# A change to a kernel

A Trainium2 kernel in raw Bass. Each change is traced through the code before it is run; then its result is given, and at the end why.

## The inputs

From the reference program:

~~~python
D_MODEL = 1024
BATCH = 1
SEQ = 256
DEPTH = 1
D_MIX = D_MODEL
D_CONV = D_MIX // 2
CONV_GROUPS = 8
D_GLA = D_MIX - D_CONV
GLA_HEADS = 4
HEAD_V = D_GLA // GLA_HEADS
HEAD_K = HEAD_V // 2
D_GLA_K = GLA_HEADS * HEAD_K
GATE_RANK = 16
GATE_NORMALIZER = 16.0
CHUNK = 64
D_FF = 2816
CONV_WIDTH = 3
EPS = 1e-6
SPLIT_SIZES = (D_CONV, D_CONV, D_CONV,
               D_GLA_K, D_GLA_K, D_GLA, D_GLA,
               GATE_RANK, GATE_RANK)
D_IN = sum(SPLIT_SIZES)
QBLK = 128
P_DIM = 256
MLA_HEADS = 8
Q_LORA = 256
KV_LORA = 128
NOPE_D = 64
ROPE_D = 32
V_D = 64
ROPE_THETA = 10000.0
ML_HEADS = 4
ML_HD = 128
ML_W = ML_HEADS * ML_HD
CONV_K = 4
MIX_W = MLA_HEADS * V_D + ML_W
IN_W = Q_LORA + KV_LORA + ROPE_D + ML_W + ML_W + ML_HEADS + ML_HEADS
N_GROUPS = 4
EXPERTS_PER_GROUP = 8
N_EXPERTS = N_GROUPS * EXPERTS_PER_GROUP
TOP_K = 2
D_EXPERT = 256
MOE_BLK = 128
_drawn_inputs = setup_inputs
def setup_inputs(seed=0):
    out = dict(first_inputs(seed))
    for name, value in second_inputs(seed + 1).items():
        if name != "x":
            out[name + "_2"] = value
    return out
def setup_inputs(seed=0):
    import zlib
    import numpy as np
    out = dict(_drawn_inputs(seed))
    spreads = {}
    factors = {'gate_bias_fwd': 2.871,
     'gate_bias_bwd': 2.804,
     'q_norm_g_2': 8.0,
     'kv_norm_g_2': 7.984,
     'conv_b_2': 3.882,
     'b_igate_2': 64.0,
     'mh_norm_g_2': 13.791,
     'ml_skip_2': 24.863,
     'b_router_group_2': 64.0,
     'b_router_expert_2': 42.057,
     'norm_ple_g_2': 64.0,
     'norm_ffn_g_2': 6.189}
    for name, (base, spread) in spreads.items():
        noise = np.random.default_rng([zlib.crc32(name.encode()), seed]).standard_normal(out[name].shape)
        drawn = base * np.exp(spread * noise) if base else spread * noise
        out[name] = jnp.asarray(drawn.astype(out[name].dtype))
    for name, factor in factors.items():
        out[name] = (out[name] * factor).astype(out[name].dtype)
    return out
~~~

## The kernel

This version passes the check below. Parts that the changes do not touch are left out, as marked.

~~~python
from contextlib import ExitStack
import numpy as np
import concourse.bass as bass
from concourse import mybir
F32 = mybir.dt.float32
F32R = mybir.dt.float32r
BF16 = mybir.dt.bfloat16
I32 = mybir.dt.int32
ALU = mybir.AluOpType
ACT = mybir.ActivationFunctionType
AX = mybir.AxisListType.X
P = 128
SEQ = 256
TB = SEQ // P
D = 1024
KD = D // P
EPS = 1e-6
# ... lines 18 to 34 left out
N_EXP, N_GRP, EPG, F_EXP = 32, 4, 8, 256
COLS = 4
CAP = P // COLS
NGRP8 = N_EXP // COLS
MAXR = SEQ // CAP
UPC, DNC = 4, 2
CPG = UPC + DNC
NCHUNK = NGRP8 * CPG
# ... lines 43 to 50 left out
def build(nc, a, out):
    with ExitStack() as ctx:
        sems = {}
        STEPS = {
# ... lines 55 to 63 left out
                         ("exp_ready", 4), ("gc_ready", 2), ("kot_ready", 2), ("gb_ready", 2),
                         ("osq_ready", 1), ("ostd_ready", 1), ("sgo_ready", 2), ("uc_ready", 3)),
            "act_mix2": (("am_ready", 1), ("cs_ready", 1), ("cstd_ready", 1), ("gln_ready", 1), ("xm_ready", 2), ("ct_high", 1), ("gi_ready", 1), ("lat_high", 3),
                         ("tap2_ready", 2), ("sz_ready", 1), ("csq_ready", 2), ("krope_spread", 2), ("tap2_late", 2), ("sz_late", 1),
# ... lines 68 to 74 stand in the diff
                         ("gates_ready", 1), ("split_high", 1), ("split_low", 1), ("ct_low", 1), ("lat_low", 3), ("conv2_done", 2), ("ucol_ready", 1),
                         ("conv2_late", 2), ("qr_ready", 2), ("qr_late", 2),
                         ("max_ready", 6), ("x_half", 1)),
            "landed_root": (("q0_landed", 16), ("uq_landed", 32)),
            "landed_root2": (("q1_landed", 16), ("wqk_landed", 16), ("wm_landed", 16)),
            "pool_root": (("q_low", 1),),
# ... lines 81 to 87 stand in the diff
        for group, steps in STEPS.items():
            base = 0
            for step, count in steps:
                shared[step] = (group, base)
                base += count
        def at(name, n):
            return n + shared[name][1] if name in shared else n
        def sig(name):
            name = shared[name][0] if name in shared else name
            if name not in sems:
                sems[name] = ctx.enter_context(nc.semaphore(name))
            return sems[name]
# ... lines 100 to 102 left out
        x_tok = sb("x_tok", [P, TB, D])
        hh_at = -(-nc.sbuf_base // 32) * 32
        hh = sb("hh", [P, 2 * TB * D])
        hn = hh[:, 0:TB * D].rearrange("p (b d) -> p b d", b=TB)
        hT = hh[:, TB * D:2 * TB * D].rearrange("p (k t) -> p k t", k=KD)
# ... lines 108 to 112 left out
        junk = sb("junk", [P, D])
        gbc_at = -(-nc.sbuf_base // 32) * 32
        gbc = sb("gbc", [P, D])
# ... lines 116 to 121 left out
        epsc = sb("epsc", [P, 1])
        prow = sb("prow", [P, P])
        par = sb("par", [P, P])
        stat = sb("stat", [P, 64])
# ... lines 126 to 170 left out
        on = tmp
# ... lines 172 to 206 left out
        PTOK = off[0] - 512
# ... lines 208 to 294 left out
        TEMP = off[0]
# ... lines 296 to 302 left out
        g4 = [v3(take(8), 2) for _ in range(4)]
        sm = [take(2) for _ in range(12)]
        first_raw = small[:, 46:47].bitcast(I32)
# ... lines 306 to 322 left out
        Yl = [rounded(f"slots_low{half}", arena_at, word, 512) for half, word in enumerate((PTOK, TEMP))]
# ... lines 324 to 391 left out
        OUT_SUMS = (34, 36, 35, 37, 44)
# ... lines 393 to 416 left out
        def _(sp):
# ... lines 418 to 505 left out
            sp.wait_ge(sig("rounds_ready"), 1)
            for n in range(RING, NITEM):
# ... lines 508 to 518 left out
                elif n == NCHUNK:
                    sp.dma_start(ring(n)[:, 0:UNIT // 2], w_moe[NGRP8 - 1, CPG - 1][:, 0:UNIT // 2]).then_inc(sig("last_landed"), 16)
# ... lines 521 to 529 left out
            for b, half, name, count in ((0, 1, "out_half", 1), (0, 0, "out_half", 2), (1, 0, "out_ready", 1), (1, 1, "out_half", 3)):
                sp.wait_ge(sig(name), count)
                o = slice(512 * half, 512 * half + 512)
                sp.dma_start(out[0, b * P:(b + 1) * P, o], hn[:, b, o]).then_inc(sig("stored"), 16)
            sp.wait_ge(sig("stored"), 64)
        @block.gpsimd
        def _(pool):
# ... lines 537 to 539 left out
            pool.memset(epsc[:], EPS).then_inc(sig("cleared"), 1)
# ... lines 541 to 558 left out
            pool.tensor_tensor(piece(panel_hl(0)[1], 0, 0), piece(panel(0), 0, 0),
                               piece(panel_hl(0)[0], 0, 0).bitcast(F32), ALU.subtract).then_inc(sig("q_low"), 1)
# ... lines 561 to 600 left out
            pool.tensor_tensor(last_dn[1][0], DN[0][:, 0], last_dn[0][0].bitcast(F32), ALU.subtract).then_inc(sig("last_low"), 1)
# ... lines 602 to 610 left out
            def lower_wo(n):
# ... lines 612 to 614 left out
                pool.tensor_tensor(wo_low[h][o], PAN[4 + h][o], wo_part(h, q).bitcast(F32), ALU.subtract).then_inc(sig("dense_rest"), 1)
# ... lines 616 to 628 left out
            lower_wo(7)
            pool.wait_ge(sig("y2_late"), at("y2_late", 1))
            pool.memset(Yp.bitcast(F32), 0.0).then_inc(sig("step_clear"), 1)
            pool.wait_ge(sig("step_clear"), 1)
# ... lines 633 to 638 stand in the diff
                pool.tensor_scalar(stat[:, 16 + b:17 + b], stat[:, 16 + b:17 + b], EPS, None, ALU.add).then_inc(sig("step_clear"), 1)
                pool.wait_ge(sig("step_clear"), 4 + b)
                pool.tensor_tensor(stat[:, 18 + b:19 + b], stat[:, 16 + b:17 + b], minus_half, ALU.pow).then_inc(sig("rple_ready"), 1)
            for b in range(TB):
                pool.wait_ge(sig("sum_ready"), b + 1)
                pool.tensor_tensor(stat[:, 22 + b:23 + b], small[:, 38 + b:39 + b], minus_half, ALU.pow).then_inc(sig("ms_ready"), 1)
        @block.scalar
        def _(act):
            def link(ins, count=[0]):
                count[0] += 1
                ins.then_inc(sig("act_chain"), 1)
                act.wait_ge(sig("act_chain"), count[0])
            act.dma_start(prow[0:NROW, :], a["rows"]).then_inc(sig("rows_landed"), 16)
            act.dma_start(frow3, a["conv_ffn"][0].rearrange("t (r c) -> r t c", c=P)).then_inc(sig("frow_landed"), 16)
            def norm(r, halves=range(TB)):
                for b in halves:
                    if r == 0:
# ... lines 656 to 667 stand in the diff
                    if h == 0:
                        act.wait_ge(sig("y_done"), n + 1)
                    else:
                        act.wait_ge(sig("yg_ready"), 2 * n + 1)
                    act.activation(junk[:, 512 * h:512 * h + 512], ps[:, 4 + 2 * b + h, :], ACT.Square, scale=D ** -0.5,
                                   accum_out=stat[:, 60 + h:61 + h]).then_inc(sig("ysq_ready"), 1)
# ... lines 674 to 678 left out
                act.activation(stat[:, 42 + 4 * r + b:43 + 4 * r + b], stat[:, 40 + 4 * r + b:41 + 4 * r + b], ACT.Sqrt,
                               bias=stat[:, 61:62]).then_inc(sig("ystd_ready"), 1)
                c = 4 * (r + 1) + b
                for h in range(2):
                    act.wait_ge(sig("xh_ready"), 2 * n + h + 1)
                    act.activation(junk[:, 512 * h:512 * h + 512], x_tok[:, b, 512 * h:512 * h + 512], ACT.Square, scale=D ** -0.5,
                                   accum_out=stat[:, 62 + h:63 + h]).then_inc(sig("xhsq_ready"), 1)
                act.wait_ge(sig("xms_ready"), n + 1)
                act.wait_ge(sig("xhsq_ready"), 2 * n + 2)
                act.activation(stat[:, c + 2:c + 3], stat[:, c:c + 1], ACT.Sqrt, bias=stat[:, 63:64]).then_inc(sig("std_ready"), 1)
                act.wait_ge(sig("rstd_ready"), n + 1)
                act.mul(hn[:, b, 512:D], x_tok[:, b, 512:D], stat[:, c + 2:c + 3]).then_inc(sig("hn_half"), 1)
# ... lines 691 to 696 left out
            act.activation(small[:, 47:48], epsc[:], ACT.Sqrt).then_inc(sig("table_ready"), 1)
# ... lines 698 to 718 left out
            act.wait_ge(sig("z_ready"), at("z_ready", 2))
            link(act.activation(t1, zz, ACT.Abs))
            link(act.activation(t1, t1, ACT.Exp, scale=-1.0))
            act.activation(t1, t1, ACT.Ln, bias=1.0).then_inc(sig("ln_ready"), 1)
# ... lines 723 to 728 left out
            act.wait_ge(sig("cum_ready"), at("cum_ready", 1))
            act.activation(E1, cum, ACT.Exp, scale=1.0 / 16).then_inc(sig("exp_ready"), 1)
            act.activation(E2, cum, ACT.Exp, scale=-1.0 / 16).then_inc(sig("exp_ready"), 1)
            act.activation(dec, tot, ACT.Exp, scale=1.0 / 16).then_inc(sig("exp_ready"), 1)
            act.wait_ge(sig("rest_ready"), 1)
            act.activation(tmp, tmp, ACT.Exp, scale=1.0 / 16).then_inc(sig("exp_ready"), 1)
# ... lines 735 to 748 left out
            act.activation(osq, ps[:, 6:8, :], ACT.Square).then_inc(sig("osq_ready"), 1)
# ... lines 750 to 752 left out
            act.activation(stat[:, 28:36], stat[:, 20:28], ACT.Sqrt, scale=1.0 / P, bias=epsc[:]).then_inc(sig("ostd_ready"), 1)
# ... lines 754 to 757 left out
            act.activation(small[:, 45:46], epsc[:], ACT.Sqrt).then_inc(sig("table_ready"), 1)
            act.dma_start(gbc[:], a["norm_mix_post"][0:1, :].broadcast_to([P, D])).then_inc(sig("gbc_landed"), 16)
# ... lines 760 to 773 left out
            for b in range(TB):
                hand_over(0, b)
                if b == 1:
                    act.dma_start(gbc[:], a["norm_ffn_post"][0:1, :].broadcast_to([P, D])).then_inc(sig("gbc_landed"), 16)
# ... lines 778 to 780 left out
            def copy_up(n, b, c0, c1):
                act.wait_ge(sig("u_done"), at("u_done", n))
                act.copy(junk[:, 512 * b + c0 * P:512 * b + c1 * P], ps[:, 5 if b and not c0 else 4, c0 * P:c1 * P]).then_inc(sig("uc_ready"), 1)
# ... lines 784 to 791 left out
            def conv_mlp(p, q, h, more=True):
# ... lines 793 to 798 left out
                for g, c in ((0, cgt[q]), (1, cvt[q])):
                    for i in range(2):
                        w = cwp[q][:, 6 * g + 3 * i + 1:6 * g + 3 * i + 2]
                        act.activation(c[:, i, :], ps[:, 2 * q + i, 256 * g:256 * g + 256], ACT.Copy,
                                       scale=w).then_inc(sig("centre_done"), 1)
# ... lines 804 to 825 left out
            for i in range(2):
                act.wait_ge(sig("up_used"), p * 4 + 2 * i + 2)
                for g, c in ((0, cgt[0]), (1, cvt[0])):
                    w = cwp[0][:, 6 * g + 3 * i + 1:6 * g + 3 * i + 2]
                    act.activation(c[:, i, :], ps[:, i, 256 * g:256 * g + 256], ACT.Copy, scale=w).then_inc(sig("centre_done"), 1)
# ... lines 831 to 836 left out
            act.activation(small[:, 46:47], epsc[:], ACT.Sqrt).then_inc(sig("table_ready"), 1)
# ... lines 838 to 855 left out
            for b in range(TB):
                act.wait_ge(sig("gz_ready"), at("gz_ready", b + 1))
                for n, o in ((QL, 0), (KVL, QL)):
                    c = 48 + 2 * b + (o > 0)
                    link(act.activation(mqT[:, 0, 0:n], ps[:, 2 + b, o:o + n], ACT.Square, scale=float(n) ** -0.5,
                                        accum_out=stat[:, c:c + 1]))
            act.activation(stat[:, 48:52], stat[:, 48:52], ACT.Sqrt, bias=epsc[:]).then_inc(sig("cstd_ready"), 1)
# ... lines 863 to 924 left out
            act.activation(ufl, ufl, ACT.Exp, scale=-1.0).then_inc(sig("floor_ready"), 1)
# ... lines 926 to 950 left out
            act.activation(small[:, 8:9], epsc[:], ACT.Sqrt).then_inc(sig("table_ready"), 1)
# ... lines 952 to 955 left out
            act.activation(mstd, mstd, ACT.Sqrt, bias=epsc[:]).then_inc(sig("mstd_ready"), 1)
            for b in range(TB):
                act.wait_ge(sig("ym_ready"), at("ym_ready", b + 1))
# ... lines 959 to 962 left out
            for half in range(2):
                act.copy(ps[:, 4 + half, :], x_tok[:, 0, 512 * half:512 * half + 512]).then_inc(sig("acc_first"), 1)
# ... lines 965 to 967 left out
            act.mul(x_tok[:, 0, :], x_tok[:, 0, :], stat[:, 14:15]).then_inc(sig("xs_ready"), 1)
            norm(3, (1,))
            act.wait_ge(sig("hT_done"), 4 * 3 + 4)
            for k in range(4, KD):
                act.activation(hT[:, k, P:SEQ], ps[:, 3, (k - 4) * P:(k - 3) * P], ACT.Copy, scale=par_c("norm_ffn_g_2", k)).then_inc(sig("h_last"), 1)
            act.activation(small[:, 8:9], epsc[:], ACT.Exp).then_inc(sig("table_ready"), 1)
            act.wait_ge(sig("acc_set"), 1)
            act.wait_ge(sig("rffn_ready"), 2)
            act.mul(x_tok[:, 1, :], x_tok[:, 1, :], stat[:, 15:16]).then_inc(sig("xs_ready"), 1)
            act.wait_ge(sig("msub_ready"), at("msub_ready", 1))
            act.activation(sm[4], sm[4], ACT.Exp).then_inc(sig("rt_exp"), 1)
            act.wait_ge(sig("gsub_ready"), at("gsub_ready", 1))
            act.activation(g4[1], g4[1], ACT.Exp).then_inc(sig("rt_exp"), 1)
            act.wait_ge(sig("first_count"), at("first_count", 1))
            for name in ("sg_ready", "ypa_ready", "ypb_ready", "aT_ready"):
                act.sem_inc(sig(name), 1)
# ... lines 984 to 992 left out
            begun = 0
            for g in range(NGRP8):
# ... lines 995 to 997 left out
                if g == 0:
                    act.wait_ge(sig("rounds_ready"), 1)
                if g + 1 < NGRP8:
                    begun = act.value_load(rint[0:1, 8 + g:9 + g], min_val=1, max_val=NGRP8 * MAXR)
            def last_weight():
                act.wait_ge(sig("moe_done"), 2)
                act.dma_start(gbc[:], a["final_norm_g_2"].rearrange("(a n) -> a n", a=1).broadcast_to([P, D])).then_inc(sig("gbc_landed"), 16)
# ... lines 1005 to 1012 left out
            def turned_ple(j):
                b, h = divmod(j, 2)
                act.wait_ge(sig("hT_done"), 4 * 4 + TURN_ORDER.index(j) + 1)
                for k in range(4):
                    last = act.activation(hT[:, 4 * h + k, b * P:(b + 1) * P], ps[:, TURN_BANK[j], k * P:(k + 1) * P], ACT.Copy,
                                          scale=par_c("norm_ple_g_2", 4 * h + k))
# ... lines 1019 to 1027 left out
            def gated(n):
# ... lines 1029 to 1031 left out
                act.activation(sgate[:, b, lo:hi], ps[:, bank, 0:hi - lo], ACT.Sigmoid, scale=stat[:, 18 + b:19 + b]).then_inc(sig("sgate_ready"), 1)
            def squared(n):
                b, lo, hi, _ = OUT_PARTS[n]
                act.wait_ge(sig("xo_ready"), n + 1)
                squares = (junk[:], hh[:, TB * D:TB * D + D])[b]
                act.activation(squares[:, lo:hi], x_tok[:, b, lo:hi], ACT.Square, scale=D ** -0.5,
                               accum_out=small[:, OUT_SUMS[n]:OUT_SUMS[n] + 1]).then_inc(sig("xsq_ready"), 1)
            def squares_ple(b):
# ... lines 1040 to 1042 left out
                act.activation((junk[:], hn[:, 0, :])[b], x_tok[:, b, :], ACT.Square, scale=D ** -0.5,
                               accum_out=stat[:, 16 + b:17 + b]).then_inc(sig("std_ready"), 1)
            def scaled(b, half):
# ... lines 1046 to 1048 left out
                act.activation(hn[o], hn[o], ACT.Copy, scale=stat[:, 22 + b:23 + b]).then_inc(sig("out_half"), 1)
# ... lines 1050 to 1052 left out
            act.copy(x_tok[:, 1, 0:512], ps[:, 6, :]).then_inc(sig("xs_ready"), 1)
# ... lines 1054 to 1066 left out
            act.activation(small[:, 42:43], epsc[:], ACT.Sigmoid).then_inc(sig("table_ready"), 1)
# ... lines 1068 to 1081 left out
        def _(dve):
            def link(ins, count=[0]):
                count[0] += 1
                ins.then_inc(sig("dve_chain"), 1)
                dve.wait_ge(sig("dve_chain"), count[0])
            def normed(b):
                std = stat[:, 2 + b:3 + b]
                dve.wait_ge(sig("std_ready"), b + 1)
                link(dve.reciprocal(std, std))
# ... lines 1091 to 1096 stand in the diff
                b, h = divmod(j, 2)
                dve.wait_ge(sig("hT_done"), j + 1)
                dve.tensor_tensor(hT[:, 4 * h:4 * h + 4, b * P:(b + 1) * P], ps[:, j, :].rearrange("p (k t) -> p k t", k=4),
                                  par_c("norm_mix_pre", 4 * h, 4).unsqueeze(2).broadcast_to([P, 4, P]),
# ... lines 1101 to 1115 left out
            def hand_over(r, gain):
                dve.wait_ge(sig("gbc_landed"), 16 * (r + 1))
                for b in range(TB):
                    n = 2 * r + b
                    dve.wait_ge(sig("y_done"), n + 1)
                    for h in (1, 0):
                        if h == 0:
                            dve.wait_ge(sig("ysq_ready"), 2 * n + 1)
                            dve.tensor_scalar(stat[:, 40 + 4 * r + b:41 + 4 * r + b], stat[:, 60:61], EPS, None,
                                              ALU.add).then_inc(sig("yms_ready"), 1)
                        dve.tensor_tensor(hn[:, b, 512 * h:512 * h + 512], ps[:, 4 + 2 * b + h, :], gbc[:, 512 * h:512 * h + 512],
# ... lines 1127 to 1129 left out
                    ry = stat[:, 42 + 4 * r + b:43 + 4 * r + b]
# ... lines 1131 to 1133 left out
                    for h in range(2):
                        o = (slice(None), b, slice(512 * h, 512 * h + 512))
                        dve.scalar_tensor_tensor(x_tok[o], hn[o], ry, x_tok[o], ALU.mult, ALU.add).then_inc(sig("xh_ready"), 1)
                    dve.wait_ge(sig("xh_ready"), 2 * n + 2)
                    dve.sem_inc(sig("x_ready"), 1)
                    c = 4 * (r + 1) + b
                    dve.wait_ge(sig("xhsq_ready"), 2 * n + 1)
                    dve.tensor_scalar(stat[:, c:c + 1], stat[:, 62:63], EPS, None, ALU.add).then_inc(sig("xms_ready"), 1)
                    dve.wait_ge(sig("std_ready"), 2 * (r + 1) + b + 1)
                    dve.reciprocal(stat[:, c + 2:c + 3], stat[:, c + 2:c + 3]).then_inc(sig("rstd_ready"), 1)
                    dve.wait_ge(sig("rstd_ready"), n + 1)
                    if n == 2:
                        dve.tensor_scalar(hn[:, 0, 0:256], x_tok[:, 0, 0:256], stat[:, c + 2:c + 3], None,
                                          ALU.mult).then_inc(sig("hn_first"), 1)
                        dve.tensor_scalar(hn[:, 0, 256:512], x_tok[:, 0, 256:512], stat[:, c + 2:c + 3], None,
                                          ALU.mult).then_inc(sig("hn_ready"), 1)
                        turn_out(r + 1, gain, 0)
                    else:
                        dve.tensor_scalar(hn[:, b, 0:512], x_tok[:, b, 0:512], stat[:, c + 2:c + 3], None,
# ... lines 1153 to 1161 left out
            def lower_h(j):
# ... lines 1163 to 1165 left out
                dve.tensor_tensor(hT_hl[1][o], hT[o], hT_hl[0][o].bitcast(F32), ALU.subtract).then_inc(sig("hT_low"), 1)
            for j in range(4):
# ... lines 1168 to 1170 left out
                dve.tensor_tensor(h1[1][o], hT[o], h1[0][o].bitcast(F32), ALU.subtract).then_inc(sig("h1_low"), 1)
            def remainder(n, chunks=range(4)):
                for c in chunks:
                    dve.wait_ge(sig("dense_high"), 4 * n + c + 1)
                    dve.tensor_tensor(piece(panel_hl(n)[1], n, c), piece(panel(n), n, c),
                                      piece(panel_hl(n)[0], n, c).bitcast(F32), ALU.subtract).then_inc(sig("dense_low"), 1)
            dve.wait_ge(sig("q_low"), 1)
            dve.sem_inc(sig("dense_low"), 1)
            remainder(0, (1, 2, 3))
            dve.wait_ge(sig("turned_par"), at("turned_par", 1))
            for t in range(3):
                dve.tensor_copy(cw.rearrange("p (r g i t) -> p t g r i", g=2, i=2, t=3)[:, t],
                                ps[:, 7, 128 + 44 * t:172 + 44 * t].rearrange("p (g r i) -> p g r i", g=2, i=2)) \
                   .then_inc(sig("params_out"), 1)
            dve.wait_ge(sig("params_out"), at("params_out", 3))
            remainder(1)
            for d, name in enumerate(("gate_bias_fwd", "gate_bias_bwd")):
                dve.wait_ge(sig("pre_done"), at("pre_done", d + 1))
                dve.tensor_tensor(v3(zz[:, d, :], 2), v3(ps[:, 4 + d, :], 2),
                                  par_c(name, 0, 2).unsqueeze(2).broadcast_to([P, 2, SEQ]), ALU.add).then_inc(sig("z_ready"), 1)
            dve.wait_ge(sig("z_ready"), at("z_ready", 2))
# ... lines 1192 to 1200 left out
            dve.tensor_tensor(v3(tmp[:, 0, :], 8), totf[:, 0:8].unsqueeze(2).broadcast_to([P, 8, CH]),
                              v3(cum[:, 0, :], 8), ALU.subtract).then_inc(sig("rest_half"), 1)
            link(dve.tensor_tensor(tmp[:, 1, :], cum[:, 1, :], la[:, 1, :], ALU.subtract))
            dve.tensor_tensor(v3(cum[:, 1, :], 8), totf[:, 8:16].unsqueeze(2).broadcast_to([P, 8, CH]),
                              v3(tmp[:, 1, :], 8), ALU.subtract).then_inc(sig("cum_ready"), 1)
            dve.wait_ge(sig("rest_half"), at("rest_half", 1))
            dve.sem_inc(sig("rest_ready"), 1)
# ... lines 1208 to 1210 left out
            for s, (dst, src, e) in enumerate(((q_in, qT, E1), (k_in, kT, E2), (k_out, kT, tmp))):
                dve.wait_ge(sig("exp_ready"), at("exp_ready", (1, 2, 4)[s]))
                for d in range(2):
                    dve.tensor_tensor(dst[:, d, :], src, e[:, d, :], ALU.mult).then_inc(sig("qk_ready"), 1)
            remainder(3)
            dve.wait_ge(sig("mask_cut"), 4)
            for g in range(4):
# ... lines 1218 to 1221 left out
                dve.tensor_tensor(PT[:, b, hh_:4:2, :], tmpP[:, :, 0, :], tmpP[:, :, 1, :],
                                  ALU.add).then_inc(sig("PT_ready"), 1)
                dve.wait_ge(sig("PT_ready"), at("PT_ready", g + 1))
# ... lines 1225 to 1232 left out
            for k in range(3):
# ... lines 1234 to 1245 left out
                dve.sem_inc(sig("S_ready"), 1)
# ... lines 1247 to 1264 left out
            dve.tensor_reduce(stat[:, 20:28], v3(osq.rearrange("p a t -> p (a t)"), 8), AX, ALU.add).then_inc(sig("oms_ready"), 1)
            dve.wait_ge(sig("y1_high"), 1)
            dve.tensor_tensor(y1[1][:, 0:4, :], yT[:, 0:4, :], y1[0][:, 0:4, :].bitcast(F32), ALU.subtract).then_inc(sig("y1_low"), 1)
# ... lines 1268 to 1280 left out
            for b in range(TB):
                o = (slice(None), slice(4, 8), slice(b * P, b * P + P))
                dve.wait_ge(sig("y1_high"), b + 2)
                dve.tensor_tensor(y1[1][o], yT[o], y1[0][o].bitcast(F32), ALU.subtract).then_inc(sig("y1_low"), 1)
            remainder(7, (2, 3))
            def split_up(p, q, chunks=range(4)):
                for c in chunks:
                    i, g = divmod(c, 2)
                    dve.wait_ge(sig("up_high"), p * 4 + c + 1)
                    dve.tensor_tensor(w_up_hl[1][:, c], U[q][:, :, g, i * P:(i + 1) * P],
                                      w_up_hl[0][:, c].bitcast(F32), ALU.subtract).then_inc(sig("up_low"), 1)
# ... lines 1292 to 1487 left out
            dve.sem_inc(sig("warg_all"), 1)
# ... lines 1489 to 1533 left out
            def lower_out(n, k, b, src):
                o = (slice(None), slice(k, k + 4), slice(b * P, b * P + P))
                dve.wait_ge(sig("y1_high"), 3 + n + 1)
                dve.tensor_tensor(h1[1][o], src, h1[0][o].bitcast(F32), ALU.subtract).then_inc(sig("y1_low"), 1)
# ... lines 1538 to 1558 left out
            dve.sem_inc(sig("mvar_ready"), 1)
# ... lines 1560 to 1562 left out
            for b in range(TB):
                for h in range(M_HEADS):
                    v = hmt[:, b, h * P:(h + 1) * P]
                    dve.tensor_scalar(v, v, mmv[:, 2 * h + b, 0:1], mstd[:, 2 * h + b:2 * h + b + 1],
                                      ALU.subtract, ALU.mult).then_inc(sig("hmn_ready"), 1)
            dve.wait_ge(sig("gates_folded"), 3)
            for b in range(TB):
# ... lines 1570 to 1574 left out
                dve.tensor_tensor(y, y, xcT[:, :, b * P:(b + 1) * P], ALU.add).then_inc(sig("ym_ready"), 1)
            dve.wait_ge(sig("ym_ready"), at("ym_ready", 2))
# ... lines 1577 to 1585 left out
            def residual(b):
                dve.wait_ge(sig(("y2_done", "y2_late")[b]), at(("y2_done", "y2_late")[b], 1))
                dve.tensor_tensor(x_tok[:, b, :], x_tok[:, b, :],
                                  ps[:, 4 + 2 * b:6 + 2 * b, :].rearrange("p a b -> p (a b)"), ALU.add).then_inc(sig("x_ready"), 1)
            def residual_half(half):
# ... lines 1591 to 1593 left out
                dve.tensor_tensor(x_tok[:, 1, o], x_tok[:, 1, o], ps[:, 6 + half, :], ALU.add).then_inc(sig(("x_half", "x_ready")[half]), 1)
            def rooted(b):
                dve.wait_ge(sig("std_ready"), 2 * 3 + b + 1)
                dve.reciprocal(stat[:, 14 + b:15 + b], stat[:, 14 + b:15 + b]).then_inc(sig("rffn_ready"), 1)
            io32 = iot0[:, 0:N_EXP].unsqueeze(1).broadcast_to([P, 2, N_EXP])
            em = e32[0]
            def wide(t, n):
                return t.unsqueeze(2).broadcast_to([P, 2, n])
            def across(t):
                return t.unsqueeze(1).broadcast_to([P, N_GRP, N_GRP])
            def along(t):
                return t.unsqueeze(2).broadcast_to([P, N_GRP, N_GRP])
            def compared(b):
                dve.wait_ge(sig("rffn_ready"), b + 1)
                dve.wait_ge(sig("logits_done"), at("logits_done", b + 1))
                link(dve.scalar_tensor_tensor(Lg[:, b, :], ps[:, b, 0:36], stat[:, 14 + b:15 + b], brt, ALU.mult, ALU.add))
                link(dve.tensor_tensor(gdiff[b], across(Lg[:, b, 0:N_GRP]), along(Lg[:, b, 0:N_GRP]), ALU.subtract))
            def selected(b):
                link(dve.tensor_tensor(gdiff[b], gdiff[b], ties, ALU.is_gt))
                link(dve.tensor_reduce(g4[2][:, b, :], gdiff[b], AX, ALU.max))
                link(dve.scalar_tensor_tensor(em[:, b, :].rearrange("p (g e) -> p g e", g=N_GRP),
                                              g4[2][:, b, :].unsqueeze(2).broadcast_to([P, N_GRP, EPG]), NEG,
                                              Lg[:, b, N_GRP:36].rearrange("p (g e) -> p g e", g=N_GRP), ALU.mult, ALU.add))
# ... lines 1617 to 1620 left out
                dve.tensor_tensor(chosen2[:, :, b, :], io32, wide(at8[:, b, 0:2], N_EXP), ALU.is_equal).then_inc(sig("sel_ready"), 1)
# ... lines 1622 to 1624 left out
            for name in ("hot_ready", "ohw_ready", "xga_ready", "xgb_ready", "a_ready", "sc_ready"):
                dve.sem_inc(sig(name), 1)
            rooted(0)
            link(dve.tensor_tensor(ties, across(iot[:, 0:N_GRP]), along(iot[:, 0:N_GRP]), ALU.is_lt))
# ... lines 1629 to 1638 left out
            gl_ = Lg[:, :, 0:N_GRP]
            dve.wait_ge(sig("sel_ready"), at("sel_ready", 2))
# ... lines 1641 to 1643 left out
            dve.tensor_scalar(first_raw, rcnt[:, 0:1], 1.0, float(CAP - 1), ALU.max, ALU.add).then_inc(sig("first_raw"), 1)
# ... lines 1645 to 1655 left out
            def lower_slots(half, n):
                bank, name = ((3, "ypa_ready"), (2, "ypb_ready"))[half]
                dve.wait_ge(sig(name), n + 1)
                dve.tensor_tensor(Yl[half], ps[:, bank, :], Yp[:, half, :].bitcast(F32), ALU.subtract).then_inc(sig("yl_ready"), 1)
# ... lines 1660 to 1668 stand in the diff
                        dve.wait_ge(sig("hot_ready"), n + g + 2)
                        dve.wait_ge(sig("oht_done"), n + 1)
                        dve.tensor_tensor(ohw4, hot4, wt, ALU.mult).then_inc(sig("ohw_ready"), 1)
# ... lines 1672 to 1675 left out
                if g < NGRP8 - 1:
                    lower_slots(0, n)
                choose(n + g + 1, n + 1, g, iot[:, bass.ds(r * CAP + CAP, CAP)])
                dve.wait_ge(sig("oht_done"), n + 2)
                dve.tensor_reduce(gslot, ps[:, 0, 0:256], AX, ALU.add).then_inc(sig("gslot_ready"), 1)
                dve.wait_ge(sig("gslot_ready"), n + 1)
                dve.wait_ge(sig("sg_ready"), n + 2)
# ... lines 1683 to 1698 stand in the diff
            link(dve.tensor_reduce(sm[5], g4[1], AX, ALU.add))
            link(dve.scalar_tensor_tensor(sm[5], sm[4], 1.0, sm[5], ALU.add, ALU.mult))
            link(dve.reciprocal(sm[6], sm[5]))
            link(dve.tensor_tensor(sm[7], sm[6], sm[4], ALU.mult))
            link(dve.tensor_tensor(e32[1], chosen2[:, 0], wide(sm[6], N_EXP), ALU.mult))
            link(dve.tensor_tensor(e32[2], chosen2[:, 1], wide(sm[7], N_EXP), ALU.mult))
            link(dve.tensor_tensor(WK, e32[1], e32[2], ALU.add))
            link(dve.tensor_reduce(rtab[:, 0:8], v3(rgt, 8), AX, ALU.add))
            link(dve.tensor_tensor_scan(rtab[:, 8:16], ones[:, 0:8], rtab[:, 0:8], 0.0, ALU.mult, ALU.add))
            dve.tensor_copy(rint[:, 8:16], rtab[:, 8:16]).then_inc(sig("rounds_ready"), 1)
            dve.wait_ge(sig("rounds_ready"), 1)
            dve.wait_ge(sig("step_clear"), 2)
# ... lines 1711 to 1717 stand in the diff
                        dve.tensor_copy(pw[:, b, 512 * half:512 * half + 512], ps[:, q % 2, :]).then_inc(sig("pw_ready"), 1)
                if g > 0:
                    choose(begun + g, begun, g, iot[:, 0:CAP])
                    rounds_of[g] = dve.value_load(rint[0:1, g:g + 1], min_val=1, max_val=MAXR)
                rounds = rounds_of[g]
                with dve.Fori(0, rounds) as r:
                    dve_step(begun + r, g, r)
                begun = dve.value_load(rint[0:1, 8 + g:9 + g], min_val=1, max_val=NGRP8 * MAXR)
            def lower_hp(j):
# ... lines 1727 to 1729 left out
                dve.tensor_tensor(hpT[1][o], hT[o], hpT[0][o].bitcast(F32), ALU.subtract).then_inc(sig("y1_low"), 1)
            def lower_gate(n):
# ... lines 1732 to 1734 left out
                dve.tensor_tensor(wpg_low[h][o], wpg[h][o], wpg_high[h][o].bitcast(F32), ALU.subtract).then_inc(sig("dense_rest"), 1)
# ... lines 1736 to 1742 left out
            for b in range(TB):
                dve.tensor_copy(x_tok[:, b, 512:D], ps[:, 5 + 2 * b, :]).then_inc(sig("x_ready"), 1)
            turned_ple(1)
            lower_slots(0, begun)
            turned_ple(3)
            dve.wait_ge(sig("moe_done"), 1)
            dve.tensor_copy(x_tok[:, 0, 0:512], ps[:, 4, :]).then_inc(sig("x_ready"), 1)
# ... lines 1750 to 1763 left out
            def finished(n):
# ... lines 1765 to 1768 left out
                dve.tensor_tensor(x_tok[o], x_tok[o], sgate[o], ALU.add).then_inc(sig("xo_ready"), 1)
            def weighted(n):
# ... lines 1771 to 1773 left out
                dve.tensor_tensor(hn[o], x_tok[o], gbc[:, lo:hi], ALU.mult).then_inc(sig("weight_ready"), 1)
# ... lines 1775 to 1778 left out
            dve.scalar_tensor_tensor(small[:, 38:39], small[:, 34:35], EPS, small[:, 35:36], ALU.add, ALU.add).then_inc(sig("sum_ready"), 1)
# ... lines 1780 to 1783 left out
            link(dve.scalar_tensor_tensor(small[:, 45:46], small[:, 36:37], EPS, small[:, 37:38], ALU.add, ALU.add))
# ... lines 1785 to 1789 left out
            dve.tensor_scalar(hn[:, 1, 0:512], hn[:, 1, 0:512], stat[:, 23:24], None, ALU.mult).then_inc(sig("out_ready"), 1)
        @block.tensor
        def _(pe):
# ... lines 1793 to 1860 left out
            pe.wait_ge(sig("params_out"), at("params_out", 3))
# ... lines 1862 to 1872 left out
            pe.wait_ge(sig("z_ready"), at("z_ready", 2))
            for g in range(4):
                b, hh = divmod(g, 2)
                r = 64 * hh
                pe.wait_ge(sig("qk_ready"), at("qk_ready", 4))
# ... lines 1878 to 1885 left out
            pe.wait_ge(sig("qk_ready"), at("qk_ready", 6))
# ... lines 1887 to 1894 left out
            pe.wait_ge(sig("PT_ready"), at("PT_ready", 2))
# ... lines 1896 to 1906 left out
            pe.wait_ge(sig("PT_ready"), at("PT_ready", 4))
# ... lines 1908 to 2254 left out
            def turn_hm():
                pe.wait_ge(sig("hmn_ready"), at("hmn_ready", 8))
# ... lines 2257 to 2280 left out
            def turn_x(r, b, halves=range(2)):
                for h in halves:
# ... lines 2283 to 2289 left out
                    for k in range(4):
                        last = pe.transpose(ps[:, j, k * P:(k + 1) * P], x_tok[:, b, (4 * h + k) * P:(4 * h + k + 1) * P], ident[:])
# ... lines 2292 to 2317 left out
            def set_sum(half):
                pe.wait_ge(sig("x_ready"), 6)
                return pe.matmul(ps[:, 6 + half, :], ident[:], x_tok[:, 1, 512 * half:512 * half + 512], start=True, stop=False,
                                 skip_group_check=True)
            for name, n in (("gxa_done", 1), ("gxb_done", 1), ("oht_done", 1), ("at_done", 1), ("upw_used", UPC), ("downw_used", DNC)):
                pe.sem_inc(sig(name), n)
            set_sum(0)
            set_sum(1).then_inc(sig("acc_set"), 1)
            pe.wait_ge(sig("sel_ready"), at("sel_ready", 2))
# ... lines 2327 to 2336 left out
            pe.wait_ge(sig("step_clear"), 2)
            pe.wait_ge(sig("first_raw"), at("first_raw", 1))
            def landed_chunk(n):
                pe.wait_ge(sig(f"ring{n % RING}_landed"), landings(n))
            def gather(n, g):
# ... lines 2342 to 2344 left out
                for h, name in ((0, "a"), (1, "b")):
                    pe.wait_ge(sig(f"xg{name}_ready"), n + 1)
                    for k in range(4 * h, 4 * h + 4):
                        for b in range(TB):
                            last = pe.matmul(ps[:, h, (k % 4) * P:(k % 4 + 1) * P], x_tok[:, b, k * P:(k + 1) * P], hot[:, b, :],
                                             start=(b == 0), stop=(b == 1))
                    last.then_inc(sig(f"gx{name}_done"), 1)
            def expert_up(n, g):
                pe.wait_ge(sig("yl_ready"), 2 * n + 1)
# ... lines 2354 to 2362 left out
                            last = pe.matmul(ps[CAP * c:CAP * c + CAP, 2, :], xg[:, k, CAP * c:CAP * c + CAP],
                                             up_chunk(CPG * g + j)[:, c, kk, :], start=(k == 0), stop=(k == KD - 1))
                    last.then_inc(sig("upw_used"), 1)
            def slots_back(b, half, low):
                return pe.matmul(ps[:, 4 + 2 * b + half, :], SC[:, b * P:(b + 1) * P], Yl[half] if low else Yp[:, half, :],
                                 start=False, stop=True, skip_group_check=True)
            def scatter(n, g, b):
                if g < NGRP8 - 1:
                    pe.wait_ge(sig("ypb_ready"), n + 1)
                    slots_back(b, 1, False)
                pe.wait_ge(sig("ypa_ready"), n + 1)
                slots_back(b, 0, False)
                pe.wait_ge(sig("yl_ready"), n * 2 + 2)
                if g < NGRP8 - 1:
                    slots_back(b, 1, True)
                slots_back(b, 0, True).then_inc(sig("scatter_done"), 1)
            def scatter_half(n):
# ... lines 2380 to 2383 left out
                pe.wait_ge(sig("yl_ready"), n * 2 + 1)
# ... lines 2385 to 2408 left out
            def expert_down(n, g):
                pe.wait_ge(sig("aT_ready"), n + 2)
                down_half(n, g, 0).then_inc(sig("downw_used"), 1)
                if g < NGRP8 - 1:
# ... lines 2413 to 2444 left out
            begun = 0
            for g in range(NGRP8):
                if g == NGRP8 - 1:
                    ple_product(begun)
                    scatter_half(begun)
                rounds = pe.value_load(first_raw[0:1, 0:1]) >> 5 if g == 0 else pe.value_load(rint[0:1, g:g + 1])
                with pe.Fori(0, rounds) as r:
                    pe_step(begun + r, g)
                if g == 0:
                    pe.wait_ge(sig("rounds_ready"), 1)
                begun = pe.value_load(rint[0:1, 8 + g:9 + g], min_val=1, max_val=NGRP8 * MAXR)
# ... lines 2456 to 2480 left out
            pe.wait_ge(sig("ypa_ready"), begun + 1)
# ... lines 2482 to 2485 left out
            pe.wait_ge(sig("yl_ready"), begun * 2 + 2)
# ... lines 2487 to 2542 left out
~~~

## The check

Each version is built for the chip and then run in the instruction-level simulator with its race detector on. The run must end, and the outputs must be finite and agree with the reference within bounds. A version can fail by a data race, a semaphore race, a deadlock, NaN or inf, wrong values, a read of memory that it has not written, or a refusal by the build. The simulator fills memory that was never written with NaN and refuses most reads of bytes that still belong to an earlier tile.

## Change 1, to the kernel above

~~~diff
--- before.py
+++ after.py
@@ -68,7 +68,7 @@
                          ("xc_ready", 2), ("qn_ready", 2), ("xc_late", 2), ("qn_late", 2), ("kn_ready", 4), ("v2_ready", 2), ("mq_ready", 2),
                          ("floor_ready", 1), ("raw_ready", 3), ("wexp_ready", 1), ("raw_late", 3), ("wexp_late", 3),
                          ("mv_ready", 2), ("e_ready", 6), ("pT_ready", 1), ("ple_turned", 2)),
-            "dve_mix1": (("params_out", 3), ("z_ready", 2), ("rest_half", 1), ("cum_ready", 1), ("qk_ready", 6), ("PT_ready", 4),
+            "dve_mix1": (("half_square", 1), ("params_out", 3), ("z_ready", 2), ("rest_half", 1), ("cum_ready", 1), ("qk_ready", 6), ("PT_ready", 4),
                          ("m_ready", 2), ("conv_a", 9), ("ya_ready", 1), ("oms_ready", 1), ("on_ready", 2),
                          ("yb_ready", 2)),
             "dve_mix2": (("hn_first", 1), ("hT_first", 2), ("gz_ready", 2), ("cn_ready", 4), ("gk_ready", 4), ("cT_ready", 2),
@@ -81,7 +81,7 @@
             "pool_low": (("const2", 9), ("last_low", 1)),
             "landed_late": (("xm_landed", 16), ("last_landed", 16)),
             "landed_later": (("zw_landed", 16), ("gate_landed", 16)),
-            "dve_route": (("hmn_ready", 8), ("ym_ready", 2), ("sel_ready", 2), ("first_raw", 1), ("msub_ready", 1), ("first_count", 1), ("gsub_ready", 1),
+            "dve_route": (("hmn_ready", 8), ("ym_ready", 2), ("sel_ready", 2), ("first_raw", 1), ("msub_ready", 1), ("gsub_ready", 1), ("first_count", 1),
                           ("pw_ready", 4)),
         }
         shared = {}
@@ -633,6 +633,8 @@
             pool.memset(SC.bitcast(F32), 0.0).then_inc(sig("step_clear"), 1)
             pool.wait_ge(sig("step_clear"), 2)
             pool.memset(minus_half, -0.5).then_inc(sig("step_clear"), 1)
+            pool.wait_ge(sig("rounds_ready"), 1)
+            pool.memset(Yl[1].bitcast(F32), 0.0).then_inc(sig("yl_ready"), 1)
             pool.wait_ge(sig("step_clear"), 3)
             for b in range(TB):
                 pool.wait_ge(sig("std_ready"), 2 * 4 + b + 1)
@@ -656,12 +658,15 @@
                         act.wait_ge(sig(f"x{b}_landed"), 16)
                     else:
                         act.wait_ge(sig("x_ready"), 2 * (r - 1) + b + 1)
-                    link(act.activation(junk[:], x_tok[:, b, :], ACT.Square, scale=D ** -0.5,
+                    n = 512 if r == 0 and b == 1 else D
+                    link(act.activation(junk[:, 0:n], x_tok[:, b, 0:n], ACT.Square, scale=D ** -0.5,
                                         accum_out=stat[:, 4 * r + b:4 * r + b + 1]))
                     if r == 0 and b == 0:
                         act.wait_ge(sig("cleared"), 8)
+                    if n < D:
+                        act.wait_ge(sig("half_square"), at("half_square", 1))
                     act.activation(stat[:, 4 * r + 2 + b:4 * r + 3 + b], stat[:, 4 * r + b:4 * r + b + 1], ACT.Sqrt,
-                                   bias=epsc[:]).then_inc(sig("std_ready"), 1)
+                                   bias=stat[:, 61:62] if n < D else epsc[:]).then_inc(sig("std_ready"), 1)
             def hand_over(r, b):
                 n = 2 * r + b
                 for h in range(2):
@@ -1091,6 +1096,10 @@
                 dve.tensor_scalar(hn[:, b, :], x_tok[:, b, :], std, None, ALU.mult).then_inc(sig("hn_ready"), 1)
             dve.wait_ge(sig("par_done"), at("par_done", 1))
             link(dve.tensor_copy(par[:, 0:NROW], ps[:, 7, 0:NROW]))
+            dve.wait_ge(sig("x1_landed"), 16)
+            link(dve.scalar_tensor_tensor(hn[:, 1, 512:D], x_tok[:, 1, 512:D], 1.0 / D, x_tok[:, 1, 512:D], ALU.mult, ALU.mult,
+                                          accum_out=stat[:, 60:61]))
+            dve.tensor_scalar(stat[:, 61:62], stat[:, 60:61], EPS, None, ALU.add).then_inc(sig("half_square"), 1)
             normed(0)
             normed(1)
             for j in range(4):
@@ -1660,9 +1669,7 @@
             def dve_step(n, g, r):
                 e0 = COLS * g
                 wt = WK[:, :, e0:e0 + COLS].unsqueeze(3).broadcast_to([P, 2, COLS, CAP])
-                if g < NGRP8 - 1:
-                    lower_slots(1, n)
-                else:
+                if g == NGRP8 - 1:
                     lower_slots(0, n)
                 for h, name in ((0, "a"), (1, "b")):
                     if h == 1:
@@ -1683,16 +1690,15 @@
                 dve.scalar_tensor_tensor(sg, sg, gslot, ps[:, 2, F_EXP:2 * F_EXP], ALU.mult, ALU.mult).then_inc(sig("a_ready"), 1)
                 dve.wait_ge(sig("scatter_done"), n * 2 + 2)
                 dve.tensor_scalar(SC, ps[:, 0, 0:256], 0.0, None, ALU.is_gt).then_inc(sig("sc_ready"), 1)
-                if g == NGRP8 - 1:
-                    lower_slots(1, n + 1)
+                lower_slots(1, n + 1)
             choose(0, 0, 0, iot[:, 0:CAP])
             dve.tensor_tensor(sm[4].unsqueeze(2), top8[:, :, 1:2], top8[:, :, 0:1], ALU.subtract).then_inc(sig("msub_ready"), 1)
             link(dve.tensor_reduce(sm[0], gl_, AX, ALU.max))
+            dve.tensor_tensor(g4[1], gl_, wide(sm[0], N_GRP), ALU.subtract).then_inc(sig("gsub_ready"), 1)
             link(dve.tensor_tensor(v3(rgt, 8), rcnt.unsqueeze(2).broadcast_to([P, NGRP8, MAXR]),
                                    marks.unsqueeze(1).broadcast_to([P, NGRP8, MAXR]), ALU.is_ge))
             with nc.allow_low_precision(reason="counts up to eight"):
                 dve.tensor_reduce(rint[:, 0:8], v3(rgt, 8), AX, ALU.add).then_inc(sig("first_count"), 1)
-            dve.tensor_tensor(g4[1], gl_, wide(sm[0], N_GRP), ALU.subtract).then_inc(sig("gsub_ready"), 1)
             dve.wait_ge(sig("first_count"), at("first_count", 1))
             rounds_of = {0: dve.value_load(rint[0:1, 0:1], min_val=1, max_val=MAXR)}
             dve.wait_ge(sig("rt_exp"), 2)
@@ -1711,7 +1717,6 @@
             begun = 0
             for g in range(NGRP8):
                 if g == NGRP8 - 1:
-                    lower_slots(1, begun)
                     for q in range(4):
                         b, half = divmod(q, 2)
                         dve.wait_ge(sig("pw_done"), at("pw_done", q + 1))
~~~

### Trace

1. The diff, hunk by hunk.
   - `half_square` enters group `dve_mix1` at base 0.
   - In `dve_route`, `gsub_ready` and `first_count` swap bases.
   - Pool waits for `rounds_ready`, clears `Yl[1]` and increments `yl_ready`.
   - ACT's `norm(0)` for b=1 squares 512 columns, waits for `half_square`, and takes `stat[:, 61:62]` as bias.
   - DVE squares `x_tok[:, 1, 512:D]` into `hn`, with sums in `stat` 60 and 61.
   - `dve_step` no longer starts with `lower_slots(1, n)` for g < 7.
   - `lower_slots(1, n + 1)` now ends every step, and the `gsub` subtraction moves up.
   - `lower_slots(1, begun)` before group 7 goes.

2. Base shift in `dve_mix1`. Does any wait keep an old number? `params_out` now occupies counts 2 to 4 and `z_ready` 5 to 6. The printed waits, such as `sig("params_out"), at("params_out", 3)`, go through `at`. On DVE `half_square` is issued before the three `params_out` copies, so count 1 is reached by `half_square` alone. ACT's `at("half_square", 1)` equals 1. This closes.

3. Swap in `dve_route`. The bases are hmn 0, ym 8, sel 10, first_raw 12, msub 13, gsub 14, first_count 15, pw 16. The code now issues msub, then `gsub_ready`, then `first_count`, so the counts reach 14, 15, 16 in that order. The moved subtraction reads `sm[0]`, whose `tensor_reduce` stands inside `link`, so the value has landed. ACT exponentiates `g4[1]` after count 15, and DVE reads the result after `dve.wait_ge(sig("rt_exp"), 2)`. The order agrees with the table.

4. Half square. Who writes `stat[:, 61:62]` before ACT reads it? DVE waits `x1_landed` 16 and forms (x/1024)·x with its sum in column 60. It is linked, since the Trainium skill's VectorE page says same-engine read-after-write needs a semaphore. Then it adds EPS into 61 and increments. ACT's Sqrt adds `stat[:, 1]`, the mean square contribution of columns 0 to 511, to 61, which gives the full mean plus EPS. The bias is a [P,1] SBUF operand, legal on ScalarE. `hn[:, 1, 512:D]` is scratch there, and `normed(1)` overwrites it after `std_ready` 2. Later ACT writes of 60 and 61 in `hand_over` follow ACT's wait. Could ACT and DVE block each other? DVE first waits `par_done`; ACT issues the `rows` DMA before `norm`, so no printed edge returns from ACT's b=1 Sqrt to that wait. This closes on the printed lines.

5. Moved remainder, counts by hand. Before the change, step n < group 7 started with `lower_slots(1, n)`, raising `yl_ready` to 2n+1, and `lower_slots(0, n)` raised it to 2n+2. Now Pool supplies count 1 in place of `lower_slots(1, 0)`, step 0 adds `lower_slots(0, 0)` for 2, and its end adds `lower_slots(1, 1)` for 3. A middle step n=5 starts at 11, reaches 12 and ends at 13. The last step of group 6 ends at 2·begun+1, which is the value that the removed call before group 7 used to reach. Group 7 keeps its two calls. The totals agree.

6. Does the moved call overwrite `Yl[1]` too early, or block? It follows `scatter_done` ≥ 2n+2, after both token blocks' low matmuls. It waits `ypb_ready` ≥ n+2, the same wait that the next trip began with before. Between trips of one group nothing else stood, so that wait needs nothing from the next DVE step. At a group boundary only `choose` now follows instead of preceding. No cycle shows.

7. Pool's memset of `Yl[1]`. The bytes start at word TEMP, where routing temporaries such as `g4` and `sm` are taken afterwards. Does a routing read survive it? `rounds_ready` comes from the last routing copy on DVE, after linked reductions, and `WK` is already formed. DVE wrote the same bytes right after that point before. The value 0 equals the old remainder of a cleared `Yp` if bank 2 agreed with it; that rests on lines left out. Pool writing SBUF is legal.

8. Who reads `Yl[1]` first? PE's `scatter` in step 0 waits `yl_ready` ≥ 2. Before `scatter_done` 2, only Pool's memset and `lower_slots(0, 0)` can contribute, so count 2 needs both. DVE's first overwrite follows `scatter_done`. The data itself is ordered.

9. The other reader of the semaphore is `expert_up`: `pe.wait_ge(sig("yl_ready"), 2 * n + 1)`, which is ≥ 1 at n=0. Which increment supplies count 1? Pool's path is `rounds_ready` 1, then memset, then increment. DVE's path is `rounds_ready` 1, `step_clear` 2, `dve_step(0, 0, 0)`, then `lower_slots(0, 0)`, whose own wait is `ypa_ready` ≥ 1, already given by ACT's `act.sem_inc`. `step_clear` 2 comes from Pool's `SC` clear, before the new memset. So does any printed line make DVE wait for the memset? `hot_ready`, `oht_done` and `gxa_done` come from DVE and PE, and PE's gather waits only for `step_clear` 2 and `first_raw`. None carries the memset.

10. Could the order come through PE? It would need DVE's `lower_slots(0, 0)` to follow a PE product issued after `expert_up`'s wait. The visible wait for gated results, `sg_ready` n+2, stands after `lower_slots(0, n)` and after `choose`. Lines 1672 to 1675 before the call are left out; nothing printed shows such a wait there. Thus the wait for 1 can be met by Pool's increment or by DVE's, and the two are unordered. Before the change both came from DVE, in order.

11. How does the kernel treat such a case elsewhere? For `q_low` Pool increments its own semaphore, and DVE waits and then does `dve.sem_inc(sig("dense_low"), 1)`, so one engine owns the count. The new `yl_ready` increment has no such handing over. The data damage would be nil, since step 0's memset does not touch bank 2, but the semaphore is ambiguous whichever arrives first.

12. Weighing. Half square, the swapped counts and the moved remainder close. What stays open is `yl_ready` ≥ 1 at n=0, with increments from two unordered engines. A semaphore race is the likeliest first failure; a hidden DVE wait in lines 1672 to 1675 would be needed to order it. In case of a pass, the riskiest access is the memset of `Yl[1]`, covered by `yl_ready` ≥ 2 in `scatter`.

Verdict before the run: it fails with a semaphore race (chance of passing: 33 in 100).

### Result

The version failed with a semaphore race.

~~~text
SemaphoreRace: PE (I-5961) waits for semaphore $172 yl_ready >= 1, which can be met by Pool (I-640) (incremented it to 1) and also by DVE (I-2710) (incremented it to 2): on hardware the wait may pass after either.
~~~

## Trying a fix

Steps 9 to 11 found this fault: PE's wait is `expert_up`'s `2 * n + 1` at n=0. Pool (I-640) is the `Yl[1]` memset; DVE (I-2710) is likely `lower_slots(0, 0)`. DVE can own `yl_ready` and raise it to 1 only after a separate Pool signal.

~~~diff
--- before.py
+++ after.py
@@ -78,5 +78,5 @@
             "landed_root": (("q0_landed", 16), ("uq_landed", 32)),
             "landed_root2": (("q1_landed", 16), ("wqk_landed", 16), ("wm_landed", 16)),
-            "pool_root": (("q_low", 1),),
+            "pool_root": (("q_low", 1), ("yl_clear", 1)),
             "pool_low": (("const2", 9), ("last_low", 1)),
             "landed_late": (("xm_landed", 16), ("last_landed", 16)),
@@ -635,5 +635,5 @@
             pool.memset(minus_half, -0.5).then_inc(sig("step_clear"), 1)
             pool.wait_ge(sig("rounds_ready"), 1)
-            pool.memset(Yl[1].bitcast(F32), 0.0).then_inc(sig("yl_ready"), 1)
+            pool.memset(Yl[1].bitcast(F32), 0.0).then_inc(sig("yl_clear"), 1)
             pool.wait_ge(sig("step_clear"), 3)
             for b in range(TB):
@@ -1715,4 +1715,6 @@
             dve.wait_ge(sig("rounds_ready"), 1)
             dve.wait_ge(sig("step_clear"), 2)
+            dve.wait_ge(sig("yl_clear"), at("yl_clear", 1))
+            dve.sem_inc(sig("yl_ready"), 1)
             begun = 0
             for g in range(NGRP8):
~~~

DVE alone now raises `yl_ready`: 1 after the memset, then 2 from `lower_slots(0, 0)`, so every later count is unchanged. `yl_clear` is count 2 of `pool_root`; Pool reaches it only after `rounds_ready`, which follows DVE's wait for `q_low`. Pool does not need anything DVE issues after `rounds_ready` to finish the memset, so no cycle appears. The remaining risk is a hidden user of bank 2 or of the TEMP bytes formerly ordered by the removed `ypb_ready` wait. Chance of passing: 83 in 100.

The patched version passed the check.

The run confirms that the handed-over count clears the race; the patched version was not run on a chip. It cures the fault but orders more than needed: DVE's first steps and `expert_up` at n=0 now follow the memset. The cause's "only after a separate Pool signal" is too strong: `expert_up` needs no cleared `Yl[1]`; `scatter` and DVE's first overwrite do. A narrower mend would let DVE raise `yl_ready` to 1 without waiting and have PE wait for `yl_clear` in `scatter` before its first read of `Yl[1]`.

## Why change 1 failed

An increment that a wait did not count is safe when it is ordered after the wait, or after the increments that the wait counted. Here DVE's increment was ordered after neither PE's wait nor Pool's increment, and the same held with the two engines exchanged. Before the change DVE owned both of the first two increments of `yl_ready`, `lower_slots(1, n)` and then `lower_slots(0, n)`, and its program order protected PE's wait.

By the printed code a chip would not be harmed. In step 0 DVE lowers only bank 3 while `expert_up` writes bank 2, and `scatter` waits for the sum of both increments.

The trace in hindsight. The forecast was right. Steps 9 and 10 decided it, by following both increments back to `rounds_ready`; step 10 rested partly on the lines left out before `lower_slots(0, n)`, and the message settles that doubt.

Step 6 is false where it says "At a group boundary only `choose` now follows instead of preceding". Register loads aside, that holds for entry to groups 1 to 6. On entry to group 7 the removed `lower_slots(1, begun)` already stood before `choose`, and the four `pw_ready` copies follow as well. Its finding of no cycle is unaffected.

Step 9 is false in two places. `expert_up` is not the only other waiter on `yl_ready`: `scatter_half` waits for `n * 2 + 1` and PE's end for `begun * 2 + 2`, but both use a `begun` of at least 1, so neither waits for count 1. And PE's `gather` does not wait only for `step_clear` 2 and `first_raw`: its printed lines also wait for `xga_ready` and `xgb_ready`, whose first counts come from DVE's `sem_inc`. Neither slip changes the conclusion that no printed line makes DVE wait for the memset.

The counts in steps 2, 3 and 5 recount correctly. The patched version keeps the half square, the swapped counts and the moved remainder, so its pass supports their closure, though no run tested any of them alone. Step 7 rested on left-out lines for bank 2.

To carry over. When an initial clear moves to another engine and takes over one increment of a counting semaphore, check every wait that this count can meet. A later wait for the sum of both increments orders the data but does not make the earlier wait unambiguous.
